# A change to a kernel

A Trainium2 kernel in raw Bass. Each change is traced through the code before it is run; then its result is given, and at the end why.

## The inputs

From the reference program:

~~~python
D_MODEL = 2048
BATCH = 1
SEQ = 256
DEPTH = 2
HEAD_DIM = 128
ATTN_WIDTH = D_MODEL // 2
N_HEADS_A = ATTN_WIDTH // HEAD_DIM
IDX_HEADS = 16
IDX_DIM = 64
INDEX_TOPK = 256
Q_BLOCK = 128
REL_BUCKETS = 32
REL_MAX_DIST = 128
CONV_CH = D_MODEL // 2
CONV_WIDTH = 31
POOL_WINDOWS = (2, 4, 8, 16)
POOL_GROUPS = len(POOL_WINDOWS)
POOL_CH = D_MODEL // POOL_GROUPS
N_GROUPS = 4
EXPERTS_PER_GROUP = 4
N_EXPERTS = N_GROUPS * EXPERTS_PER_GROUP
EXPERT_FF = D_MODEL // 4
INNER_TOPK = 2
IN_SPLITS = (ATTN_WIDTH, HEAD_DIM, HEAD_DIM, IDX_HEADS * IDX_DIM, IDX_DIM, IDX_HEADS, 2 * CONV_CH)
IN_WIDTH = sum(IN_SPLITS)
MIX_WIDTH = ATTN_WIDTH + CONV_CH
N_EVEN = (DEPTH + 1) // 2
N_ODD = DEPTH // 2
NORM_EPS = 1e-6
kernel_name = "dsa_conformer_pool_hmoe_hybrid"
_drawn_inputs = setup_inputs
def setup_inputs(seed: int = 0) -> dict:
    key = jax.random.key(seed)
    ks = jax.random.split(key, 24)
    def nrm(k, shape, scale):
        return jax.random.normal(k, shape, jnp.float32) * scale
    def gain(k, shape):
        return 1.0 + 0.05 * jax.random.normal(k, shape, jnp.float32)
    return {
        "x": nrm(ks[0], (BATCH, SEQ, D_MODEL), 1.0),
        "rel_bias": nrm(ks[1], (REL_BUCKETS, N_HEADS_A), 0.5),
        "mix_norm_e": gain(ks[2], (N_EVEN, D_MODEL)),
        "w_in_e": nrm(ks[3], (N_EVEN, D_MODEL, IN_WIDTH), D_MODEL ** -0.5),
        "q_norm_e": gain(ks[4], (N_EVEN, HEAD_DIM)),
        "k_norm_e": gain(ks[5], (N_EVEN, HEAD_DIM)),
        "conv_w_e": nrm(ks[6], (N_EVEN, CONV_WIDTH, CONV_CH), CONV_WIDTH ** -0.5),
        "conv_b_e": nrm(ks[7], (N_EVEN, CONV_CH), 0.02),
        "conv_ln_g_e": gain(ks[8], (N_EVEN, CONV_CH)),
        "conv_ln_b_e": nrm(ks[9], (N_EVEN, CONV_CH), 0.02),
        "w_out_e": nrm(ks[10], (N_EVEN, MIX_WIDTH, D_MODEL), MIX_WIDTH ** -0.5),
        "mix_norm_o": gain(ks[11], (N_ODD, D_MODEL)),
        "pool_w_o": nrm(ks[12], (N_ODD, POOL_GROUPS, POOL_CH, POOL_CH), POOL_CH ** -0.5),
        "pool_scale_o": gain(ks[13], (N_ODD, D_MODEL)),
        "ffn_norm": gain(ks[14], (DEPTH, D_MODEL)),
        "router_group_w": nrm(ks[15], (DEPTH, D_MODEL, N_GROUPS), D_MODEL ** -0.5),
        "router_group_b": nrm(ks[16], (DEPTH, N_GROUPS), 0.01),
        "router_expert_w": nrm(ks[17], (DEPTH, D_MODEL, N_EXPERTS), D_MODEL ** -0.5),
        "router_expert_b": nrm(ks[18], (DEPTH, N_EXPERTS), 0.01),
        "w_gate": nrm(ks[19], (DEPTH, N_EXPERTS, D_MODEL, EXPERT_FF), D_MODEL ** -0.5),
        "w_up": nrm(ks[20], (DEPTH, N_EXPERTS, D_MODEL, EXPERT_FF), D_MODEL ** -0.5),
        "w_down": nrm(ks[21], (DEPTH, N_EXPERTS, EXPERT_FF, D_MODEL), EXPERT_FF ** -0.5),
    }
def setup_inputs(seed=0):
    import zlib
    import numpy as np
    out = dict(_drawn_inputs(seed))
    spreads = {}
    factors = {'q_norm_e': 2.822,
     'k_norm_e': 2.755,
     'conv_ln_b_e': 3.107,
     'router_group_b': 3.613,
     'router_expert_b': 4.706}
    for name, (base, spread) in spreads.items():
        noise = np.random.default_rng([zlib.crc32(name.encode()), seed]).standard_normal(out[name].shape)
        drawn = base * np.exp(spread * noise) if base else spread * noise
        out[name] = __import__('jax').numpy.asarray(drawn.astype(out[name].dtype))
    for name, factor in factors.items():
        out[name] = (out[name] * factor).astype(out[name].dtype)
    return out
~~~

## The kernel

This version passes the check below. Parts that the changes do not touch are left out, as marked.

~~~python
from contextlib import ExitStack
import numpy as np
import concourse.bass as bass
from concourse import mybir
ALU = mybir.AluOpType
ACT = mybir.ActivationFunctionType
F32 = mybir.dt.float32
I32 = mybir.dt.int32
F32R = mybir.dt.float32r
X = mybir.AxisListType.X
P = 128
D = 2048
SEQ = 256
NT = SEQ // P
KC = D // P
# ... lines 16 to 20 left out
CC = CCH // P
PAD = TAPS - 1
WINDOWS = (2, 4, 8, 16)
NG, EPG = 4, 4
# ... lines 25 to 35 left out
GG0 = 3408
KVW = 256
IKW = 80
RING = 6
BLK = 4 * 512
HALF = BLK // 2
SPLITS = 4
ROUND = NG * EPG * 12
PASS_BLOCKS = EPG * 12
UNITS = [(0, "g"), (0, "u"), (1, "g"), (0, "d"), (1, "u"), (2, "g"), (1, "d"), (2, "u"), (3, "g"), (2, "d"),
# ... lines 46 to 51 stand in the diff
CW_ROWS = TAPS * CC
CW_HALF = CW_ROWS // 2
def mixer0_jobs():
    jobs = [("kvi", (0, 1)), ("iq0", (4, 5)), ("kT", (6,)), ("iq1", (0, 1)), ("flip", (2, 3, 4, 5))]
    jobs += [(f"il{i}", (6 + i % 2,)) for i in range(12)]
    jobs += [("a0", (2, 3)), ("g0", (4, 5)), ("q0", (0, 1)), ("q1", (2, 3))]
    jobs += [(f"qT{i}", ((6, 7, 0, 1)[i],)) for i in range(4)]
    jobs += [("lg0", (6, 7)), ("lg1", (0, 1, 2, 3)), ("a1", (4, 5)), ("g1", (6, 7))]
    jobs += [(f"pT{i}", (i % 4,)) for i in range(6)]
    jobs += [(f"oT{i}", ((2, 3, 0, 1)[i],)) for i in range(4)]
# ... lines 62 to 66 left out
BANKS = dict(JOBS)
# ... lines 68 to 73 left out
    before = [n for n, banks in JOBS[:JOB_AT[name]] if bank in banks]
# ... lines 75 to 80 left out
def build(nc, a):
    x_in, out = a["x"], a["out"]
    ctx = ExitStack()
    with ctx:
# ... lines 85 to 88 left out
        x_sb = sb("x_sb", [P, NT, D])
        xn = sb("xn", [P, NT * D])
        split_hi = sb("split_hi", [P, SPLITS, HALF], F32R)
        split_lo = sb("split_lo", [P, SPLITS, HALF], F32R)
        cat = sb("cat", [P, 4 * D], F32R)
# ... lines 94 to 107 left out
        before = const_sb[:, P:2 * P]
# ... lines 109 to 114 left out
        def cut(at, *shape):
            n = int(np.prod(shape))
            assert at + n <= WORK, (at, n)
            flat = work[:, at:at + n]
            if len(shape) == 2:
                flat = flat.rearrange("p (a b) -> p a b", b=shape[1])
            if len(shape) == 3:
                flat = flat.rearrange("p (a b c) -> p a b c", b=shape[1], c=shape[2])
            return flat, at + n
        GAIN_AT = CC * (PAD + SEQ) + CC * SEQ
        gain, _ = cut(GAIN_AT, D)
# ... lines 126 to 162 left out
            return [cat[:, at + i * a * b:at + (i + 1) * a * b].rearrange("p (a b) -> p a b", b=b) for i in range(2)]
        hT = cat_cut(0, KC, SEQ)
        convT = cat_cut(0, CC, SEQ)
        attnT = cat_cut(2 * D, HEADS, SEQ)
        dT = cat_cut(0, KC, SEQ)
        hgT = cat_cut(0, KC, P)
        actT = cat_cut(2 * D, FC, P)
        y = [cat[:, (2 + i) * D:(3 + i) * D] for i in range(2)]
        scale_bc, o2 = cut(8020, D)
# ... lines 172 to 177 stand in the diff
        pick, o3 = cut(o3, NT, P)
        comb_now, o3 = cut(o3, NT, EPG)
        comb_slot, o3 = cut(o3, EPG)
        lgt, o3 = cut(o3, NT, 20)
        oneh, o3 = cut(o3, NT, NG)
        sel1, o3 = cut(o3, NT, NG)
        sel2, o3 = cut(o3, NT, NG)
        t4a, o3 = cut(o3, NT, NG)
        t4b, o3 = cut(o3, NT, NG)
# ... lines 187 to 196 left out
        assert o3 <= GAIN_AT
# ... lines 198 to 201 left out
        npass_i = sb("npass_i", [P, 4], I32)
        ps = ctx.enter_context(nc.psum_tensor("ps", [P, 8, 512], F32))
# ... lines 204 to 216 left out
        x_stored = sem("x_stored")
# ... lines 218 to 221 left out
        x_ready = sem("x_ready")
# ... lines 223 to 272 left out
        gain_in = sem("gain_in")
        tap_made = sem("tap_made")
        diag_done = sem("diag_done")
        gained = sem("gained")
        squared = sem("squared")
        pooled_hi = sem("pooled_hi")
        pool_in = [sem(f"pool_in{s}") for s in range(NG)]
        moe = []
        for l in range(2):
            moe.append({n: sem(f"{n}_{l}") for n in (
# ... lines 283 to 289 stand in the diff
        def in_block(kq, col, n):
            return lambda slot: [(ring[:, slot, 0:4 * n].rearrange("p (k n) -> p k n", k=4),
                                  w_in[:, 4 * kq:4 * kq + 4, col:col + n])]
        def kvi_block(kq):
            def parts(slot):
                out = []
                for h in range(2):
                    rows = slice(4 * kq + 2 * h, 4 * kq + 2 * h + 2)
                    mid, end = h * HALF + 2 * KVW, h * HALF + 2 * (KVW + IKW)
                    out.append((ring[:, slot, h * HALF:mid].rearrange("p (k n) -> p k n", k=2), w_in[:, rows, K0:K0 + KVW]))
                    out.append((ring[:, slot, mid:end].rearrange("p (k n) -> p k n", k=2), w_in[:, rows, IK0:IK0 + IKW]))
# ... lines 301 to 323 left out
        def unit_done(eng, l, p, e, kind):
            eng.wait_ge(moe[l]["used"], p * (2 * PASS_BLOCKS) + (8 * (UNITS.index((e, kind)) + 1) + SPLITS))
# ... lines 326 to 346 left out
        def _(sp):
            for t in range(NT):
                sp.dma_start(x_sb[:, t, :], x_in[0, t * P:(t + 1) * P, :]).then_inc(x_loaded[t], 16)
            sp.dma_start(gain, a["mix_norm_e"].partition_broadcast(P)).then_inc(gain_in, 16)
            def small_loads():
                for dst, name in ((rel_sb, "rel_bias"), (one_hot, "one_hot")):
                    sp.dma_start(dst, a[name]).then_inc(rows_in, 16)
                row = lambda name, n: a[name][0].rearrange("(c p) -> c p", p=P)
                for at, src, n in ((V_CB, row("conv_b_e", CC), CC), (V_LG, row("conv_ln_g_e", CC), CC),
                                   (V_LB, row("conv_ln_b_e", CC), CC), (V_QN, a["q_norm_e"], 1),
                                   (V_KN, a["k_norm_e"], 1)):
                    sp.dma_start(vec_rows[at:at + n, 0, :], src).then_inc(rows_in, 16)
                taps = a["conv_w_e"][0].rearrange("w (c p) -> (w c) p", p=P)
                for h in range(2):
                    sp.dma_start(vec_rows[0:CW_HALF, 1 + h, :], taps[h * CW_HALF:(h + 1) * CW_HALF, :]).then_inc(rows_in, 16)
                for l in range(2):
                    sp.dma_start(router_w[:, l, :, 0:NG], a["router_group_w"][l].rearrange("(p k) g -> p k g", k=KC)) \
                        .then_inc(const_in, 16)
                    sp.dma_start(router_w[:, l, :, NG:20], a["router_expert_w"][l].rearrange("(p k) g -> p k g", k=KC)) \
                        .then_inc(const_in, 16)
                    sp.dma_start(router_b[:, l, 0:NG], a["router_group_b"][l:l + 1, :].partition_broadcast(P)) \
                        .then_inc(const_in, 16)
                    sp.dma_start(router_b[:, l, NG:20], a["router_expert_b"][l:l + 1, :].partition_broadcast(P)) \
                        .then_inc(const_in, 16)
            for b, parts in enumerate(mixer_blocks):
# ... lines 372 to 374 left out
                if b >= RING:
                    sp.wait_ge(mixer_lo, 2 * (b - RING + 1))
                for dst, src in parts(s):
                    sp.dma_start(dst, src).then_inc(mixer_in[s], 16)
            def load_moe(l, g, j):
                sp.dma_start(ring[:, moe_slot(l, j):moe_slot(l, j) + 1, :], moe_source(l, g, j)) \
                    .then_inc(moe[l]["in"][moe_slot(l, j)], 16)
            def stream_round(l, base):
                split = moe[l]["lo"]
                with sp.Fori(0, NG - 1) as g:
                    for j in range(RING, PASS_BLOCKS):
                        sp.wait_ge(split, g * (2 * PASS_BLOCKS) + 2 * (base + j - RING + 1))
                        if UNITS[j // 4] == (0, "d") and j % 4 == 0:
                            sp.sem_inc(down_started, 1)
                        load_moe(l, g, j)
                    for j in range(RING):
                        sp.wait_ge(split, g * (2 * PASS_BLOCKS) + 2 * (base + PASS_BLOCKS + j - RING + 1))
                        load_moe(l, g + 1, j)
                for j in range(RING, PASS_BLOCKS):
                    sp.wait_ge(split, 2 * ((NG - 1) * PASS_BLOCKS + base + j - RING + 1))
                    load_moe(l, NG - 1, j)
            for l in range(2):
                for j in range(RING):
                    owner = MOE0[l] + j - RING
                    if l == 0:
                        sp.wait_ge(mixer_lo, 2 * (owner + 1))
                    elif owner < POOL0:
                        sp.wait_ge(moe[0]["lo"], splits_more + 2 * (owner - MOE0[0] + 1))
                    else:
                        sp.wait_ge(pool_lo, 2 * (owner - POOL0 + 1))
                    load_moe(l, 0, j)
                stream_round(l, 0)
                sp.wait_ge(moe[l]["route_done"], 1)
                more = sp.value_load(npass_i[0:1, 2 * l + 1:2 * l + 2], min_val=0, max_val=NG)
                with sp.If(more > 0):
                    for j in range(RING):
                        sp.wait_ge(moe[l]["lo"], 2 * (ROUND + j - RING + 1))
                        load_moe(l, 0, j)
                    stream_round(l, ROUND)
                if l == 0:
                    splits_more = more * (2 * PASS_BLOCKS)
                    for g in range(NG):
                        sp.wait_ge(moe[0]["lo"], splits_more + 2 * (ROUND - RING + g + 1))
# ... lines 418 to 426 stand in the diff
                pool.wait_ge(sq_done, NT * (i + 1))
                nc.gpsimd.tensor_scalar(meansq[:, i], sumsq[:, i], 1.0 / D, EPS, ALU.mult, ALU.add) \
                    .then_inc(ms_done, 1)
                pool.wait_ge(ms_done, i + 1)
                nc.gpsimd.tensor_tensor(rstd[:, i], meansq[:, i], minus_half[:, 0:NT], ALU.pow) \
                    .then_inc(rstd_done, 1)
            def head_root(n, dst, tmp, src, width):
                nc.gpsimd.tensor_scalar(tmp, src, 1.0 / HD, EPS, ALU.mult, ALU.add).then_inc(head_ms, 1)
                pool.wait_ge(head_ms, n + 1)
                nc.gpsimd.tensor_tensor(dst, tmp, minus_half[:, 0:width], ALU.pow).then_inc(head_rs, 1)
# ... lines 437 to 442 left out
            def convolve(c, first, last):
# ... lines 444 to 448 left out
                for w in range(first, last):
# ... lines 450 to 455 left out
                    step(nc.gpsimd.tensor_tensor(conv[:, c, :], tap_out[:, w % 2, :], before, ALU.add))
# ... lines 457 to 460 left out
            for i in range(2):
                convolve(POOL_CHUNKS[0], 16 * i, (16, TAPS)[i])
                for t in range(NT):
                    pool.wait_ge(hsq_done, NT * i + t + 1)
                    heads = slice(4 * i, 4 * i + 4)
                    head_root(1 + NT * i + t, hrs[:, t, heads], hms[:, t, heads], hsq[:, t, heads], 4)
            convolve(POOL_CHUNKS[1], 0, TAPS)
            for n in range(SHARED_TAPS):
                c, w = SHARED_CHUNKS[n % 2], n // 2
                pool.wait_ge(tap_made, n + 1)
                if w:
                    pool.wait_ge(pool_step, steps[0] - 1)
                before = conv[:, c, :] if w else vec_sb[:, V_CB + c:V_CB + c + 1].to_broadcast([P, SEQ])
# ... lines 474 to 482 stand in the diff
                return nc.scalar.activation(out, in_, ACT.Copy, scale=scale)
            act.dma_start(const_sb[:], a["const"]).then_inc(ident_in, 16)
            def norm(i):
                if i:
                    act.wait_ge(x_ready, i)
                else:
                    act.wait_ge(x_loaded[1], 16)
                nc.scalar.activation(xn[:, D:2 * D], x_sb[:, 1, :], ACT.Square,
                                     accum_out=sumsq[:, i, 1:2]).then_inc(sq_done, 1)
# ... lines 492 to 498 left out
            def split_to(end):
                for u in range(at[0], end):
# ... lines 501 to 505 left out
                    copy(split_hi[:, u % SPLITS, 0:n], raw_half(b % RING, u % 2, n)).then_inc(mixer_hi, 1)
                at[0] = end
            def split_past(name, more):
                split_to(STREAM_END[name] + more)
            for q in range(8):
                t, kq = q // 4, q % 4
                act.wait_ge(xT_done, q + 1)
                copy(hT[0][:, 4 * kq:4 * kq + 4, t * P:(t + 1) * P],
# ... lines 514 to 516 left out
            copy(vec_sb[:, 0:V_LG], ps[:, 2, 0:V_LG])
            copy(vec_sb[:, V_LG:V_QN], ps[:, 2, V_LG:V_QN], 0.5)
            copy(vec_sb[:, V_QN:V_ROWS], ps[:, 2, V_QN:V_ROWS])
            copy(cw_sb[:], ps[:, 2, 64:64 + CW_ROWS], 0.5).then_inc(vec_out, 1)
            act.wait_ge(vec_done, 2)
            copy(bias_row, ps[0:HEADS, 3, :]).then_inc(vec_out, 1)
# ... lines 523 to 526 left out
            copy(v_sb, ps[:, 0:2, P:2 * P])
            for h in range(2):
                copy(ik2[:, :, h * ID:(h + 1) * ID], ps[:, 0:2, KVW:KVW + ID])
            copy(iw_sb, ps[:, 0:2, KVW + ID:KVW + IKW], IH ** -0.5 * ID ** -0.5).then_inc(kvi_out, 1)
# ... lines 531 to 539 left out
            copy(kT, ps[:, 6, 0:SEQ], vec_sb[:, V_KN:V_KN + 1])
            copy(ikT, ps[:, 6, SEQ:2 * SEQ]).then_inc(kT_out, 1)
            def iq_copy(i):
                wait_job(f"iq{i}")
                first = BANKS[f"iq{i}"][0]
                copy(iqT[:, 4 * i:4 * i + 4, :].rearrange("p c s -> p (c s)"),
# ... lines 546 to 550 left out
            copy(bias_sb.rearrange("p h s -> p (h s)"), ps[:, 2:6, :].rearrange("p b n -> p (b n)")).then_inc(bias_out, 1)
# ... lines 552 to 574 left out
            for i in range(4):
# ... lines 576 to 579 left out
                copy(qT[:, 4 * hq:4 * hq + 4, t * P:(t + 1) * P],
# ... lines 581 to 589 left out
            for t, lg in enumerate((logits0, bias_sb)):
                split_past("a1", 3 + 2 * t)
                act.wait_ge(prob_step, t + 1)
                for h in range(HEADS):
                    last = copy(lg[:, h, :], lg[:, h, :], srec[:, t, h:h + 1])
                last.then_inc(prob_done, 1)
            for i in range(6):
# ... lines 597 to 600 left out
                copy(dst, ps[:, BANKS[f"pT{i}"][0], :]).then_inc(pT_out, 1)
            split_past("g1", 2)
            for i in range(4):
                t, hq = i // 2, i % 2
                wait_job(f"oT{i}")
                copy(attnT[0][:, 4 * hq:4 * hq + 4, t * P:(t + 1) * P],
# ... lines 607 to 611 left out
            for n in range(SHARED_TAPS):
# ... lines 613 to 615 left out
                copy(products[n % 4], uT[:, c, w:w + SEQ], cw_sb[:, w * CC + c:w * CC + c + 1]).then_inc(tap_made, 1)
# ... lines 617 to 619 left out
            for h in range(2):
                act.wait_ge(ln_step, 2 + h)
                half = slice(4 * h, 4 * h + 4)
                nc.scalar.activation(vsq[:, half, :], conv[:, half, :], ACT.Square).then_inc(squared, 1)
            split_past("wa3", 4)
            def hi_of_conv(j):
                act.wait_ge(conv_done, j + 1)
                copy(convT[0][:, 2 * j:2 * j + 2, :], conv[:, 2 * j:2 * j + 2, :]).then_inc(conv_hi, 1)
# ... lines 628 to 641 left out
            def moe_act(l):
                m = moe[l]
                norm(1 if l == 0 else 3)
                for q in range(0, 8, 2):
                    t, kq = q // 4, q % 4
                    act.wait_ge(xT_done, 8 * (1 + l) + q + 1)
                    copy(hT32[:, 4 * kq:4 * kq + 4, t * P:(t + 1) * P], ps[:, q, :].rearrange("p (k s) -> p k s", k=4)) \
                        .then_inc(xT_out, 1)
                def split(p, first, last):
                    for u in range(first, last):
                        if u % 2 == 0:
                            act.wait_ge(m["in"][moe_slot(l, u // 2)],
                                        p * (16 * PASS_BLOCKS // RING) + 16 * (u // 2 // RING + 1))
                        act.wait_ge(m["used"], p * (2 * PASS_BLOCKS) + (u + 1))
                        copy(split_hi[:, u % SPLITS, :], raw_half(moe_slot(l, u // 2), u % 2)).then_inc(m["hi"], 1)
                split(0, 0, 4)
# ... lines 658 to 661 left out
                act.wait_ge(m["route_done"], 1)
# ... lines 663 to 666 left out
                def slots_hi(p, q):
                    act.wait_ge(m["gathered"], p * 4 + (q + 1))
                    copy(hgT[0][:, 4 * q:4 * q + 4, :], ps[:, GATHER_BANK[q], :].rearrange("p (k s) -> p k s", k=4)) \
# ... lines 670 to 672 left out
                def y_hi():
                    for b in range(4):
                        copy(y[0][:, b * 512:(b + 1) * 512], ps[:, BANK_Y + b, :]).then_inc(m["y_hi"], 1)
                def one_pass(p, first_pass=False):
                    def turned(e):
                        act.wait_ge(m["actT_done"], p * EPG + (e + 1))
                        copy(actT[0], ps[:, BANK_T, :].rearrange("p (k s) -> p k s", k=FC)).then_inc(m["actT_hi"], 1)
                    def tanh(e):
                        unit_done(act, l, p, e, "g")
                        nc.scalar.activation(th_gate[:, e % 2, :], ps[:, e % 2, :], ACT.Tanh, scale=0.5) \
                            .then_inc(m["th_gate_done"], 1)
# ... lines 684 to 698 stand in the diff
                        if e < EPG - 1:
                            split(p, gate + 12, gate + 20)
                    split(p, gate + 12, 92)
                    for q in range(3):
                        slots_hi(p + 1, q)
                    turned(EPG - 1)
                    split(p, 92, 94)
                    slots_hi(p + 1, 3)
                    split(p, 94, 96)
                more = act.value_load(npass_i[0:1, 2 * l + 1:2 * l + 2], min_val=0, max_val=NG)
                n = act.value_load(npass_i[0:1, 2 * l:2 * l + 1], min_val=NG, max_val=2 * NG)
                one_pass(0, True)
                with act.Fori(1, n) as p:
                    one_pass(p)
                unit_done(act, l, more + (NG - 1), EPG - 1, "d")
                y_hi()
            moe_act(0)
            norm(2)
            for u in range(2 * NG):
                if u == SPLITS:
                    for i in range(8):
                        act.wait_ge(dT_done, i + 1)
                        copy(dT[0][:, 2 * i:2 * i + 2, :], ps[:, i, :].rearrange("p (c s) -> p c s", c=2)).then_inc(pooled_hi, 1)
# ... lines 722 to 726 left out
                copy(split_hi[:, u % SPLITS, :], raw_half((POOL0 + u // 2) % RING, u % 2)).then_inc(pool_hi, 1)
            moe_act(1)
        @block.vector
        def _(dve):
# ... lines 731 to 739 left out
            def norm(i, permuted):
                if i:
                    dve.wait_ge(x_ready, i)
                else:
                    dve.wait_ge(x_loaded[0], 16)
                stt(out=xn[:, 0:D], in0=x_sb[:, 0, :], scalar=1.0, in1=x_sb[:, 0, :], op0=ALU.mult, op1=ALU.mult,
# ... lines 746 to 751 left out
                for t in range(NT):
                    dst, src, by = xn[:, t * D:(t + 1) * D], x_sb[:, t, :], gain
# ... lines 754 to 757 left out
            def low(dst, full, hi):
                return tt(dst, full, hi.bitcast(F32), ALU.subtract)
            def split_channels():
                for q in range(8):
                    t, kq = q // 4, q % 4
                    at = (slice(None), slice(4 * kq, 4 * kq + 4), slice(t * P, (t + 1) * P))
# ... lines 764 to 776 left out
            def convolve(first, last):
                for n in range(first, last):
                    c, w = conv_ops[n]
                    tap = cw_sb[:, w * CC + c:w * CC + c + 1]
                    if w == 0:
                        ts(conv[:, c, :], uT[:, c, 0:SEQ], tap, vec_sb[:, V_CB + c:V_CB + c + 1], ALU.mult, ALU.add) \
                            .then_inc(conv_step, 1)
                    else:
                        dve.wait_ge(conv_step, n - 1)
                        stt(out=conv[:, c, :], in0=uT[:, c, w:w + SEQ], scalar=tap, in1=conv[:, c, :],
                            op0=ALU.mult, op1=ALU.add).then_inc(conv_step, 1)
            at = [0, 0]
            taps_open = [DVE_TAPS // 2]
            def split_to(end, taps=0):
                for u in range(at[0], end):
# ... lines 792 to 795 left out
                    more = min(taps, taps_open[0] - at[1])
                    convolve(at[1], at[1] + more)
                    at[1] += more
                at[0] = end
            def split_past(name, more, taps=0):
                split_to(STREAM_END[name] + more, taps)
            def gated_input(i):
# ... lines 803 to 805 left out
                stt(out=uT[:, 4 * i:4 * i + 4, PAD:PAD + SEQ], in0=th_glu, scalar=1.0,
                    in1=ps[:, first:first + 2, :].rearrange("p b (c s) -> p (b c) s", s=SEQ),
                    op0=ALU.add, op1=ALU.mult).then_inc(u_done, 1)
                dve.wait_ge(u_done, i + 1)
            def normalise_q(i):
                for t in range(NT):
                    dve.wait_ge(qsq_done, NT * i + t + 1)
                    nc.vector.tensor_reduce(hsq[:, t, 4 * i:4 * i + 4],
                                            qn[:, t, 512 * i:512 * i + 512].rearrange("p (h d) -> p h d", h=4),
                                            X, ALU.add).then_inc(hsq_done, 1)
# ... lines 816 to 831 left out
            for i in range(12):
# ... lines 833 to 836 left out
                for m, h in enumerate(heads):
# ... lines 838 to 840 left out
                    last = stt(out=score[:, t, 0:S], in0=il_relu[:, i % 2, m * S:(m + 1) * S], scalar=iw_sb[:, t, h:h + 1],
                               in1=causal[:, SEQ - S:SEQ] if start else score[:, t, 0:S], op0=ALU.mult, op1=ALU.add)
# ... lines 843 to 866 left out
            for t in range(NT):
                S = (t + 1) * P
                stt(out=picked[:, t, 0:S], in0=picked[:, t, 0:S], scalar=NEG, in1=causal[:, SEQ - S:SEQ],
                    op0=ALU.add, op1=ALU.add).then_inc(topk_step, 1)
            split_past("q0", 1)
            dve.wait_ge(topk_step, n + 4)
            for t, (dst, src) in enumerate(((logits0, bias_sb[:, :, P:SEQ]), (bias_sb, bias_sb))):
                S = (t + 1) * P
                tt(dst, src, picked[:, t, 0:S].unsqueeze(1).to_broadcast([P, HEADS, S]), ALU.add).then_inc(logit_step, 1)
# ... lines 876 to 884 left out
            for t, (flat, lg) in enumerate(((flat0, logits0), (flat1, bias_sb))):
                wait_job(f"lg{t}")
                first, end = BANKS[f"lg{t}"][0], BANKS[f"lg{t}"][-1] + 1
                src = ps[:, first:end, :].rearrange("p b n -> p (b n)")
                stt(out=flat, in0=src, scalar=HD ** -0.5, in1=flat, op0=ALU.mult, op1=ALU.add).then_inc(logit_step, 1)
# ... lines 890 to 899 left out
            for i in range(4):
                t, hq = i // 2, i % 2
                part = (slice(None), slice(4 * hq, 4 * hq + 4), slice(t * P, (t + 1) * P))
# ... lines 903 to 909 left out
            def add_x(n, t, bank):
                cols = x_sb[:, t, n * 512:(n + 1) * 512]
                tt(cols, ps[:, bank, :], cols, ALU.add).then_inc(x_added, 1)
# ... lines 913 to 929 left out
            ts(rvar, ps[:, BANKS["var"][0], 0:NT], 1.0 / CCH, EPS, ALU.mult, ALU.add).then_inc(ln_step, 1)
# ... lines 931 to 940 left out
            def silu(j):
                dve.wait_ge(th_conv_done, j + 1)
                two = conv[:, 2 * j:2 * j + 2, :]
                stt(out=two, in0=th_conv[:, 2 * j:2 * j + 2, :], scalar=1.0, in1=two, op0=ALU.add, op1=ALU.mult) \
                    .then_inc(conv_done, 1)
            def lo_of_conv(j):
                dve.wait_ge(conv_hi, j + 1)
                two = slice(2 * j, 2 * j + 2)
# ... lines 949 to 967 left out
            tick_off().then_inc(x_ready, 1)
            dve.wait_ge(const_in, 16 * 8)
            def moe_dve(l):
                m = moe[l]
                norm(1 if l == 0 else 3, True)
                turned_channels(1 + l)
                def split(p, first, last):
                    for u in range(first, last):
                        dve.wait_ge(m["hi"], p * (2 * PASS_BLOCKS) + (u + 1))
                        low(split_lo[:, u % SPLITS, :], raw_half(moe_slot(l, u // 2), u % 2), split_hi[:, u % SPLITS, :]) \
                            .then_inc(m["lo"], 1)
                split(0, 0, 4)
# ... lines 980 to 993 left out
                chain(tt(lgt, src, router_b[:, l, :].unsqueeze(1).to_broadcast([P, NT, 20]), ALU.add))
# ... lines 995 to 999 left out
                chain(nc.vector.tensor_reduce(col(1), ex_g, X, ALU.add))
# ... lines 1001 to 1006 left out
                chain(nc.vector.tensor_reduce(el, prod.rearrange("p t (g e) -> p t e g", g=NG), X, ALU.add))
                first_max(sel1, el, col(3))
                chain(stt(out=t4b, in0=sel1, scalar=NEG, in1=el, op0=ALU.mult, op1=ALU.add))
# ... lines 1010 to 1012 left out
                chain(tt(sel1, sel1, sel2, ALU.add))
                dve.wait_ge(m["exp_out"], 2)
                chain(tt(wgt, ex_e, sel1, ALU.mult))
                chain(nc.vector.tensor_reduce(col(5), wgt, X, ALU.add))
# ... lines 1017 to 1027 left out
                chain(stt(out=rank_in[:, :, 0:NG], in0=rank, scalar=1.0, in1=oneh, op0=ALU.add, op1=ALU.mult))
                chain(ts(rank_in[:, :, NG:2 * NG], rank_in[:, :, 0:NG], -1.0 - P, None, ALU.add))
                chain(ts(rank_in[:, :, 0:NG], rank_in[:, :, 0:NG], -1.0, None, ALU.add))
# ... lines 1031 to 1033 left out
                chain(nc.vector.tensor_copy(npass_i[:, 2 * l + 1:2 * l + 2], cnt[:, 1:2]))
                chain(ts(cnt[:, 2:3], cnt[:, 1:2], float(NG), None, ALU.add))
                chain(nc.vector.tensor_copy(npass_i[:, 2 * l:2 * l + 1], cnt[:, 2:3]))
                tick_off().then_inc(m["x_moved"], 1)
                tick_off().then_inc(m["route_done"], 1)
# ... lines 1039 to 1043 left out
                def slots_lo(p, q):
                    dve.wait_ge(m["slots_hi"], p * 4 + (q + 1))
                    part = (slice(None), slice(4 * q, 4 * q + 4))
                    low(hgT[1][part], ps[:, GATHER_BANK[q], :].rearrange("p (k s) -> p k s", k=4), hgT[0][part]) \
                        .then_inc(m["gather_out"], 1)
                def y_lo(p, b):
                    dve.wait_ge(m["y_hi"], p * 4 + (b + 1))
                    cols = slice(b * 512, (b + 1) * 512)
                    low(y[1][:, cols], ps[:, BANK_Y + b, :], y[0][:, cols]).then_inc(m["y_lo"], 1)
                def add_y(p, i):
                    t, b = i // 4, i % 4
                    dve.wait_ge(m["scattered"], p * 8 + (i + 1))
                    cols = x_sb[:, t, b * 512:(b + 1) * 512]
                    tt(cols, ps[:, BANK_Y + b, :], cols, ALU.add).then_inc(m["x_moved"], 1)
# ... lines 1058 to 1060 left out
                def one_pass(p, first_pass=False):
                    def gate(e):
                        dve.wait_ge(m["th_gate_done"], p * EPG + (e + 1))
                        stt(out=gated[:, e % 2, :], in0=th_gate[:, e % 2, :], scalar=1.0, in1=ps[:, e % 2, :],
                            op0=ALU.add, op1=ALU.mult).then_inc(m["gated_done"], 1)
                    def times_up(e):
                        dve.wait_ge(m["gated_done"], p * EPG + (e + 1))
                        dve.wait_ge(m["misc_out"], p + 1)
                        unit_done(dve, l, p, e, "u")
                        by_j = lambda t: t.rearrange("p (j k) -> p j k", k=FC)
                        stt(out=act.rearrange("p (k j) -> p j k", k=FC), in0=by_j(gated[:, e % 2, :]),
                            scalar=comb_slot[:, e:e + 1], in1=by_j(ps[:, 2, :]), op0=ALU.mult, op1=ALU.mult) \
                            .then_inc(m["act_done"], 1)
                    def turned_lo(e):
                        dve.wait_ge(m["actT_hi"], p * EPG + (e + 1))
                        low(actT[1], ps[:, BANK_T, :].rearrange("p (k s) -> p k s", k=FC), actT[0]).then_inc(m["actT_out"], 1)
# ... lines 1077 to 1087 stand in the diff
                    split(p, 16, 20)
                    times_up(0)
                    for e in range(1, EPG):
                        at = 8 * UNITS.index((e, "g"))
                        split(p, at + 4, at + 10)
                        turned_lo(e - 1)
                        split(p, at + 10, at + 12)
                        if e == 1:
                            dve.wait_ge(m["misc_done"], p + 1)
                            pick_tokens(p + 1)
                        split(p, at + 12, at + 13)
                        gate(e)
                        if e < EPG - 1:
                            split(p, at + 13, at + 28)
                            times_up(e)
                    split(p, at + 13, 92)
                    times_up(EPG - 1)
                    for q in range(3):
                        slots_lo(p + 1, q)
                    turned_lo(EPG - 1)
                    split(p, 92, 94)
                    slots_lo(p + 1, 3)
                    split(p, 94, 96)
                more = dve.value_load(npass_i[0:1, 2 * l + 1:2 * l + 2], min_val=0, max_val=NG)
                n = dve.value_load(npass_i[0:1, 2 * l:2 * l + 1], min_val=NG, max_val=2 * NG)
                one_pass(0, True)
                with dve.Fori(1, n) as p:
# ... lines 1115 to 1120 stand in the diff
                tick_off().then_inc(x_ready, 1)
            moe_dve(0)
            norm(2, False)
            dve.wait_ge(scale_in, 32)
            def pool_split(u):
                dve.wait_ge(pool_hi, u + 1)
                low(split_lo[:, u % SPLITS, :], raw_half((POOL0 + u // 2) % RING, u % 2), split_hi[:, u % SPLITS, :]) \
                    .then_inc(pool_lo, 1)
            for u in range(SPLITS):
                pool_split(u)
# ... lines 1131 to 1134 left out
            for i in range(8):
# ... lines 1136 to 1143 left out
                cols = x_sb[:, t, g * 512:(g + 1) * 512]
                tt(cols, mixed[:, i % 2, :], cols, ALU.add).then_inc(mix_step, 1)
            dve.wait_ge(mix_step, 16)
            tick_off().then_inc(x_ready, 1)
            moe_dve(1)
        @block.tensor
        def _(pe):
# ... lines 1151 to 1162 left out
            def turn_x(i, n):
                for q in range(8):
# ... lines 1165 to 1167 left out
                    for k in range(4 * kq, 4 * kq + 4):
                        last = turn(ps[:, q, (k % 4) * P:(k % 4 + 1) * P], xn[:, t * D + k * P:t * D + (k + 1) * P])
# ... lines 1170 to 1181 left out
            def pick_parts(parts, *index):
                return [part[index] for part in parts]
            ALL = slice(None)
# ... lines 1185 to 1192 left out
            def channels_job(name, between=lambda q: None):
                start_job(name)
                for q in range(8):
                    between(q)
                    w = next_unit(2, 512)
                    for k in range(2):
                        first, end = q == 0 and k == 0, q == 7 and k == 1
                        for c in range(4):
                            last = product(ps[:, BANKS[name][c // 2], (c % 2) * SEQ:(c % 2 + 1) * SEQ],
                                           pick_parts(w, ALL, k, slice(c * P, (c + 1) * P)), pick_parts(hT, ALL, 2 * q + k),
                                           first and c % 2 == 0, end, skip_group_check=True)
                    last.then_inc(mixer_used, 1)
            def tokens_job(name, between=lambda q: None):
                start_job(name)
                for q in range(8):
                    between(q)
                    w = next_unit(2, 512)
                    for k in range(2):
                        for t, b in enumerate(BANKS[name]):
                            last = product(ps[:, b, :], pick_parts(hT, ALL, 2 * q + k, slice(t * P, (t + 1) * P)),
                                           pick_parts(w, ALL, k), q == 0 and k == 0, q == 7 and k == 1)
                    last.then_inc(mixer_used, 1)
            def kvi_job():
                start_job("kvi")
                for q in range(8):
# ... lines 1218 to 1221 left out
                    for k in range(2):
                        first, end = q == 0 and k == 0, q == 7 and k == 1
                        for t in range(NT):
                            h = pick_parts(hT, ALL, 2 * q + k, slice(t * P, (t + 1) * P))
                            product(ps[:, t, 0:KVW], h, pick_parts(kv, ALL, k), first, end, skip_group_check=True)
                            last = product(ps[:, t, KVW:KVW + IKW], h, pick_parts(ki, ALL, k), False, end,
                                           skip_group_check=True)
                    last.then_inc(mixer_used, 1)
            def out_job(name, parts, between=lambda q: None):
                start_job(name)
                for q in range(4):
                    between(q)
                    w = next_unit(2, 512)
                    for k in range(2):
                        for t, b in enumerate(BANKS[name]):
                            last = product(ps[:, b, :], pick_parts(parts, ALL, 2 * q + k, slice(t * P, (t + 1) * P)),
# ... lines 1238 to 1255 left out
            def indexer(i):
# ... lines 1257 to 1259 left out
                for m, h in enumerate(heads):
                    rows = slice((h % 2) * ID, (h % 2 + 1) * ID)
# ... lines 1262 to 1376 left out
            def moe_pe(l):
                m = moe[l]
                pe.sem_inc(m["used"], SPLITS)
# ... lines 1380 to 1391 left out
                def gather(p, quads=range(4)):
                    pe.wait_ge(m["pick_ready"], p + 1)
                    for q in quads:
                        if q >= 2:
                            pe.wait_ge(m["gather_out"], p * 4 + (q - 1))
                        for k in range(4 * q, 4 * q + 4):
                            for t in range(NT):
                                last = mm(ps[:, GATHER_BANK[q], (k % 4) * P:(k % 4 + 1) * P],
                                          xn[:, t * D + k * P:t * D + (k + 1) * P], pick[:, t, :],
                                          start=(t == 0), stop=(t == NT - 1))
# ... lines 1402 to 1413 stand in the diff
                    last.then_inc(m["scattered"], 1)
                def one_pass(p, first_pass=False):
                    unit_no = [0]
                    def weights(k, n):
                        u = unit_no[0]
                        unit_no[0] += 1
                        pe.wait_ge(m["lo"], p * (2 * PASS_BLOCKS) + (u + 1))
                        return unit(u % SPLITS, k, n)
                    def project(bank, between=lambda q: None):
                        for q in range(8):
                            w = weights(2, 512)
                            for k in range(2):
                                last = product(ps[:, bank, :], pick_parts(hgT, ALL, 2 * q + k), pick_parts(w, ALL, k),
                                               q == 0 and k == 0, q == 7 and k == 1)
                            last.then_inc(m["used"], 1)
                            between(q)
                    def turn_act(e):
                        pe.wait_ge(m["act_done"], p * EPG + (e + 1))
                        if e == 0:
                            pe.wait_ge(m["misc_out"], p + 1)
                        for k in range(FC):
                            last = turn(ps[:, BANK_T, k * P:(k + 1) * P], act[:, k * P:(k + 1) * P])
# ... lines 1436 to 1443 stand in the diff
                                for n in range(2):
                                    last = product(ps[:, BANK_Y + 2 * half + n, :], pick_parts(actT, ALL, k),
                                                   pick_parts(w, ALL, n), e == 0 and k == 0, e == EPG - 1 and k == FC - 1)
# ... lines 1447 to 1456 stand in the diff
                                last = mm(ps[:, BANK_T, SEQ:SEQ + EPG], pick[:, t, :], comb_now[:, t, :],
                                          start=(t == 0), stop=(t == NT - 1))
                            last.then_inc(m["misc_done"], 1)
                    for e, kind in UNITS:
                        if kind == "g":
                            project(e % 2, (lambda q: turn_act(e - 1) if q == 5 else None) if e else beside_first)
                        elif kind == "u":
                            project(BANK_U, (lambda q: None) if e else (lambda q: beside_first(8 + q)))
                            if e == EPG - 1:
                                gather(p + 1, range(3))
                                turn_act(e)
                                gather(p + 1, range(3, 4))
                        else:
                            down(e)
                more = pe.value_load(npass_i[0:1, 2 * l + 1:2 * l + 2], min_val=0, max_val=NG)
                n = pe.value_load(npass_i[0:1, 2 * l:2 * l + 1], min_val=NG, max_val=2 * NG)
                one_pass(0, True)
# ... lines 1474 to 1480 stand in the diff
            for c in range(KC):
                bank, off, g = c // 2, (c % 2) * SEQ, c // 4
                mm(ps[:, bank, off:off + SEQ], xn[:, c * P:(c + 1) * P], band[:, 0, g * SEQ:(g + 1) * SEQ],
                   start=True, stop=False)
                last = mm(ps[:, bank, off + P:off + SEQ], xn[:, D + c * P:D + (c + 1) * P],
                          band[:, 1, g * SEQ + P:(g + 1) * SEQ], start=False, stop=True)
                if c % 2:
                    last.then_inc(dT_done, 1)
            for g in range(NG):
# ... lines 1490 to 1492 left out
                for t in range(NT):
                    for h in range(2):
                        w = unit((2 * g + h) % SPLITS, 2, 512)
                        for k in range(2):
                            last = product(ps[:, 2 * g + t, :], pick_parts(dT, ALL, 4 * g + 2 * h + k, slice(t * P, (t + 1) * P)),
# ... lines 1498 to 1502 left out
    before = (i[:, None] < i[None, :]).astype(np.float32)
# ... lines 1504 to 1521 left out
def kernel(**inputs):
# ... lines 1523 to 1529 left out
    aps["out"] = nc.dram_tensor("out_0", (1, SEQ, D), F32, kind="ExternalOutput").ap()
# ... lines 1531 to 1533 left out
~~~

## The check

Each version is built for the chip and then run in the instruction-level simulator with its race detector on. The run must end, and the outputs must be finite and agree with the reference within bounds. A version can fail by a data race, a semaphore race, a deadlock, NaN or inf, wrong values, a read of memory that it has not written, or a refusal by the build. The simulator fills memory that was never written with NaN and refuses most reads of bytes that still belong to an earlier tile. The race detector takes semaphore waits and drains, with what follows from them, as order. Queue order serves between TensorE's matmuls and transposes, except in the row-tile case below; on another engine it does not order a compute instruction's write after an earlier compute instruction's read, whatever the distance. It also counts as data races, when nothing orders them, two engines on one PSUM bank and 32-partition quadrant, reads included; two matmuls from different row tiles of one tiling mode into one bank and quadrant; and two Pool instructions in which different Q7 cores both read or both write the same 16 partitions, the cores being counted from each operand's start partition. A wait on an engine's compute instruction covers its earlier compute instructions. Most reads of SBUF or PSUM bytes last written under another tensor's name are refused, padding included.

## Change 1, to the kernel above

~~~diff
--- before.py
+++ after.py
@@ -46,6 +46,7 @@
          (3, "u"), (3, "d")]
 BANK_U, BANK_T, BANK_Y = 2, 3, 4
 GATHER_BANK = (0, 1, 0, 1)
+SCATTER_AT = (1, 3, 5, 7, 9, 11, 13, 14)
 NPASS = 2 * NG + 1
 V_CB, V_LG, V_LB, V_QN, V_KN = 0, CC, 2 * CC, 3 * CC, 3 * CC + 1
 V_ROWS = 3 * CC + 2
@@ -172,6 +173,9 @@
         band, o2 = cut(o2, NT, 4 * SEQ)
         mixed, o2 = cut(o2, 2, 512)
         hT32, _ = cut(8020, KC, SEQ)
+        STAGES = 3
+        stage, end = cut(GAIN_AT + D, STAGES, 512)
+        assert end <= 8020
         th_gate, o3 = cut(0, 2, 512)
         gated, o3 = cut(o3, 2, 512)
         act, o3 = cut(o3, 512)
@@ -283,7 +287,7 @@
                 "router_done", "route_step", "exp_out", "exp_in", "rank_done", "route_done", "pick_ready", "gathered", "gather_out",
                 "rank_in", "misc_done", "misc_out", "th_gate_done", "gated_done", "act_done",
                 "actT_done", "actT_out", "slots_hi",
-                "actT_hi", "y_hi", "y_lo", "scattered", "x_moved", "hi", "lo", "used")})
+                "actT_hi", "staged", "y_hi", "y_lo", "scattered", "x_moved", "hi", "lo", "used")})
             moe[l]["in"] = [sem(f"moe_in{l}_{s}") for s in range(RING)]
         w_in = a["w_in_e"][0].rearrange("(p k) n -> p k n", k=KC)
         w_out = a["w_out_e"][0].rearrange("(c p) n -> p c n", p=P)
@@ -418,9 +422,13 @@
                         sp.dma_start(ring[:, (POOL0 + g) % RING, :].rearrange("p (k n) -> p k n", k=4),
                                      a["pool_w_o"][0, g].rearrange("(k p) n -> p k n", p=P)) \
                             .then_inc(pool_in[g], 16)
-            sp.wait_ge(x_ready, 4)
-            sp.dma_start(out[0].rearrange("(t p) d -> p t d", p=P), x_sb[:]).then_inc(x_stored, 16)
-            sp.wait_ge(x_stored, 16)
+                else:
+                    for i in range(8):
+                        t, b = i // 4, i % 4
+                        sp.wait_ge(moe[1]["x_moved"], more * 8 + (8 * (NG - 1) + i + 2))
+                        cols = slice(b * 512, (b + 1) * 512)
+                        sp.dma_start(out[0, t * P:(t + 1) * P, cols], x_sb[:, t, cols]).then_inc(x_stored, 16)
+            sp.wait_ge(x_stored, 16 * 8)
         @block.gpsimd
         def _(pool):
             def root(i):
@@ -474,9 +482,21 @@
                 step(nc.gpsimd.tensor_tensor(conv[:, c, :], products[n % 4], before, ALU.add))
             pool.wait_ge(ln_step, 4)
             nc.gpsimd.tensor_tensor(rstd_conv, rvar, minus_half[:, 0:NT], ALU.pow).then_inc(ln_pool, 1)
+            def add_passes(l):
+                m = moe[l]
+                pool.wait_ge(m["route_done"], 1)
+                n = pool.value_load(npass_i[0:1, 2 * l:2 * l + 1], min_val=NG, max_val=2 * NG)
+                with pool.Fori(1, n) as p:
+                    for i in range(8):
+                        t, b = i // 4, i % 4
+                        pool.wait_ge(m["staged"], (p - 1) * 8 + (i + 1))
+                        cols = x_sb[:, t, b * 512:(b + 1) * 512]
+                        nc.gpsimd.tensor_tensor(cols, stage[:, i % STAGES, :], cols, ALU.add).then_inc(m["x_moved"], 1)
             root(1)
+            add_passes(0)
             root(2)
             root(3)
+            add_passes(1)
         @block.scalar
         def _(act):
             def copy(out, in_, scale=1.0):
@@ -684,15 +704,24 @@
                     if not first_pass:
                         split(p, 0, 4)
                         y_hi()
-                    split(p, 4, 11)
-                    tanh(0)
-                    split(p, 11, 16)
+                    for u in range(4, 19):
+                        split(p, u, u + 1)
+                        if not first_pass and u - 3 in SCATTER_AT:
+                            i = SCATTER_AT.index(u - 3)
+                            act.wait_ge(m["scattered"], (p - 1) * 8 + (i + 1))
+                            if i == 0:
+                                act.wait_ge(m["x_moved"], (p - 1) * 8 + 1)
+                            if i >= STAGES:
+                                act.wait_ge(m["x_moved"], (p - 1) * 8 + (i - STAGES + 2))
+                            copy(stage[:, i % STAGES, :], ps[:, BANK_Y + i % 4, :]).then_inc(m["staged"], 1)
+                        if u == 10:
+                            tanh(0)
                     act.wait_ge(m["misc_done"], p + 1)
                     copy(pickT[:], ps[:, BANK_T, 0:NT * P].rearrange("p (t s) -> p t s", t=NT))
                     copy(comb_slot, ps[:, BANK_T, NT * P:NT * P + EPG]).then_inc(m["misc_out"], 1)
                     for e in range(1, EPG):
                         gate = 8 * UNITS.index((e, "g"))
-                        split(p, 16 if e == 1 else gate - 4, gate + 10)
+                        split(p, 19 if e == 1 else gate - 4, gate + 10)
                         turned(e - 1)
                         split(p, gate + 10, gate + 12)
                         tanh(e)
@@ -1077,11 +1106,8 @@
                     if not first_pass:
                         split(p, 0, 4)
                     for i in range(12):
-                        if not first_pass:
-                            if i < 4:
-                                y_lo(p - 1, i)
-                            else:
-                                add_y(p - 1, i - 4)
+                        if not first_pass and i % 2 == 0 and i < 8:
+                            y_lo(p - 1, i // 2)
                         split(p, 4 + i, 5 + i)
                         if i == 8:
                             gate(0)
@@ -1115,6 +1141,7 @@
                     one_pass(p)
                 for b in range(4):
                     y_lo(more + (NG - 1), b)
+                dve.wait_ge(m["x_moved"], more * 8 + (8 * (NG - 1) + 1))
                 for i in range(8):
                     add_y(more + (NG - 1), i)
                 dve.wait_ge(m["x_moved"], n * 8 + 1)
@@ -1402,12 +1429,14 @@
                         last.then_inc(m["gathered"], 1)
                 pe.wait_ge(m["route_done"], 1)
                 gather(0)
-                def scatter(p, i):
+                def scatter(p, i, last_pass=False):
                     t, b = i // 4, i % 4
                     if t == 0:
                         pe.wait_ge(m["y_lo"], p * 4 + (b + 1))
+                    elif last_pass:
+                        pe.wait_ge(m["x_moved"], p * 8 + (b + 2))
                     else:
-                        pe.wait_ge(m["x_moved"], p * 8 + (b + 2))
+                        pe.wait_ge(m["staged"], p * 8 + (b + 1))
                     for part in range(2):
                         last = mm(ps[:, BANK_Y + b, :], pickT[:, t, :], y[part][:, b * 512:(b + 1) * 512],
                                   start=part == 0, stop=part == 1)
@@ -1436,8 +1465,8 @@
                         last.then_inc(m["actT_done"], 1)
                     def down(e):
                         pe.wait_ge(m["actT_out"], p * EPG + (e + 1))
-                        if e == 0:
-                            pe.wait_ge(m["x_moved"], p * 8 + 1)
+                        if e == 0 and not first_pass:
+                            pe.wait_ge(m["staged"], p * 8)
                         for k in range(FC):
                             for half in range(2):
                                 w = weights(2, 512)
@@ -1447,10 +1476,9 @@
                                 last.then_inc(m["used"], 1)
                     pe.wait_ge(m["gather_out"], p * 4 + 4)
                     def beside_first(u):
-                        i = u - 1 if u < 5 else u - 4
-                        if not first_pass and (1 <= u < 5 or 8 <= u < 12):
-                            scatter(p - 1, i)
-                        if u == 12:
+                        if not first_pass and u in SCATTER_AT:
+                            scatter(p - 1, SCATTER_AT.index(u))
+                        if u == 15:
                             for t in range(NT):
                                 turn(ps[:, BANK_T, t * P:(t + 1) * P], pick[:, t, :])
                             for t in range(NT):
@@ -1474,7 +1502,7 @@
                 with pe.Fori(1, n) as p:
                     one_pass(p)
                 for i in range(8):
-                    scatter(more + (NG - 1), i)
+                    scatter(more + (NG - 1), i, True)
             moe_pe(0)
             pe.wait_ge(xn_done, NT * 3)
             pe.wait_ge(scale_in, 32)
~~~

### Trace

**Step 1. Hunks in order.**
- `SCATTER_AT` lists eight unit numbers.
- `stage` takes three 512-column slots of `work` from `GAIN_AT + D`.
- Semaphore `staged` is added per layer.
- SP's one final store becomes eight, each waiting on `moe[1]["x_moved"]`.
- Pool gains `add_passes(l)`, which adds `stage` into `x_sb` and increments `x_moved`.
- ACT's splits 4..18 interleave with copies of banks 4..7 into `stage`; `tanh(0)` stays after split 10; the e=1 split starts at 19.
- DVE drops the in-loop `add_y`, spaces out `y_lo`, and waits on `x_moved` before its final adds.
- PE's `scatter` waits on `staged` inside the loop and on `x_moved` at the end; `down(0)` waits on `staged`; scatters move to `SCATTER_AT`; the pick turn moves from u=12 to u=15.

**Step 2. Space and legality of `stage`.** CC=8 and PAD=30, so GAIN_AT = 8·286 + 8·256 = 4336. `gain` spans 4336..6384 and `stage` spans 6384..7920, below the asserted 8020. `assert o3 <= GAIN_AT` keeps the MoE scratch below it; `hT32` and `scale_bc` start at 8020. Cuts made in lines 126 to 162 are left out; the printed lines show no MoE tensor in that range. ACT reads PSUM and writes fp32 SBUF. The Pool add has only SBUF operands, which suits the Trainium skill's PSUM rule that GpSimd cannot touch PSUM. Every slot is written by ACT before Pool's `staged` wait lets it be read. The total semaphore count is not visible.

**Step 3. Are `x_moved` values consistent with two producers?** DVE's tick gives 1, before `route_done`. Pool waits for `route_done`, then runs p=1..n-1, giving 8(n-1) increments. With n = more+4, DVE's new wait is `more*8 + 8*3 + 1` = 8(n-1)+1, exactly tick plus Pool. Only then do DVE's eight adds follow, ending at 8n+1, as `n*8 + 1` requires. For n=4 these are 25 and 33; for n=8, 57 and 65. Pool and DVE increments never overlap, so no threshold can be met by the wrong producer.

**Step 4. Can a `stage` slot be overwritten while Pool reads it?** In pass p, copy i≥3 waits for (p-1)·8+i-1. That is the tick, the earlier passes' adds, and this pass's adds 0..i-3, so slot i%3 is free. For i=0 the wait is (p-1)·8+1, meaning all earlier adds; this also frees slots 1 and 2, last used by copies 7 and 5. At p=1 it needs only the tick. ACT's waits settle the reuse.

**Step 5. Pool against itself on `x_sb`.** Add i of pass p+1 touches the columns of add i of pass p. Its `staged` wait follows ACT's i=0 wait on all of pass p's adds, so a semaphore chain orders them. All operands start at partition 0, so each core stays in its own partitions. Other accesses: DVE's final adds follow the new wait, and ACT's and DVE's later norms follow `x_ready`. ACT's norm read before the MoE loop precedes its own `staged` copies through semaphores, because PE's transposes depend on it.

**Step 6. Do PE, ACT and DVE deadlock at p=1?** `split(u)` needs unit u-4 used. ACT copies scatter i after split `SCATTER_AT[i]+3`, and PE scatters right after unit `SCATTER_AT[i]`.
- i=0: ACT has hi 4; PE finishes unit 1 using splits 0 and 1; `y_lo` 0 comes before DVE's split 4. Progress.
- i=1: after unit 3, needs `y_lo` 1 at DVE trip 2, after hi 5. ACT issued hi 6 before waiting.
- i=2 and i=3: need `y_lo` after hi 7 and hi 9; ACT has 8 and 10.
- i=4: after unit 9, waits for `staged` (p-1)·8+1, long done; ACT has hi 12.
- i=6 and i=7: after units 13 and 14; ACT has hi 16 and 17.

DVE's `gate(0)` sits after split 12. Its tanh follows ACT's split 10 and copy 3, before hi 11, so no circle forms.

**Step 7. The moved pick turn.** Unit 15 needs lo 15, DVE's trip 11. ACT reaches the `misc_done` wait after split 18, which needs only unit 14. DVE's split 19 waits for ACT's hi 19, issued after `misc_out`, and neither waits on lo 19 to get there. `times_up(0)` needs units through 15. ACT then splits 19..25 and calls `turned(0)`; split 25 needs unit 21, after which PE calls `turn_act(0)`. `pickT` is rewritten after `misc_done`, which follows scatter 7 at u=14 on PE. The order holds without a cycle.

**Step 8. Waits lost with DVE's in-loop `add_y`.** Does `y_lo` now overwrite `y[1]` while PE still scatters from it? `y_lo(p-1)` waits for `y_hi`, which ACT issues after waiting on all eight `scattered` of pass p-1; those scatters read the old `y`. Closed. Next, `y[0]` starts at column 2D, as does `actT`: is `actT` written over live `y[0]`? `turned(0)` on ACT follows the i=7 `scattered` wait, and DVE's `actT[1]` write waits for `actT_hi`. Each scatter with t=0 followed `y_lo`, so DVE's read of `y[0]` is also finished.

**Step 9. PSUM banks 4..7.** A t=0 scatter follows `y_lo`, which follows `y_hi`, so both readers are done. A t=1 scatter waits for `staged` of that bank. `down(0)` waits for 8p, equal to all of pass p's copies. The first pass has no such wait, but PE's `route_done` wait already follows the tick that used to guard it. In the final call, t=1 waits for 8(n-1)+b+2, DVE's add b. No two engines share a bank unordered.

**Step 10. SP stores.** In the `else` branch `more` is layer 1's. Store i waits for 8(n-1)+i+2, met by DVE's add i, and reads just those columns. Eight stores give 128, the last wait. The weight stream is fully issued first, so SP's later waits starve no one. All 256 rows and 2048 columns are covered. The Trainium skill warns about shared DMA semaphores, but here only the full sum is awaited.

**Step 11. Weighing.** The riskiest new access is Pool's read-modify-write of `x_sb` across passes, closed by ACT's `if i == 0` wait on `x_moved`. What remains uncertain is unseen use of `work` columns 6384..7920 and the semaphore total. No fault follows from the printed lines, so the forecast is that the version passes.

Verdict before the run: it passes the check (chance of passing: 84 in 100).

### Result

The version passed the check.

## Why change 1 passed

A near version deadlocked:

~~~text
DeadlockException: Deadlock detected!
simulate(): machine quiescent with 8 timeline(s) still parked — deadlock:
  Core 0: PE waits for ACT, ACT waits for PE.
  The program has branches, so an instruction said to be still to come may never run.
  Core 0: PE is stuck at I-10918 (RegisterAlu, just before kernel.py:1206): staged_0 (Sem198) is 7 and must be >= 8. ACT I-3356 (Activation, kernel.py:503) adds 1 on each pass of its loop, and ACT is stuck in that loop at I-3508; 6 more instructions would add to it.
[cut]
~~~

From that version to this one:

~~~diff
--- before.py
+++ after.py
@@ -707,6 +707,6 @@
                     for u in range(4, 19):
                         split(p, u, u + 1)
-                        if not first_pass and u - 2 in SCATTER_AT:
-                            i = SCATTER_AT.index(u - 2)
+                        if not first_pass and u - 3 in SCATTER_AT:
+                            i = SCATTER_AT.index(u - 3)
                             act.wait_ge(m["scattered"], (p - 1) * 8 + (i + 1))
                             if i == 0:
~~~

It holds because ACT makes all eight copies in every looped pass. The easiest place to break it is the index match inside `for u in range(4, 19):`. With `u - 3 in SCATTER_AT`, where `SCATTER_AT = (1, 3, 5, 7, 9, 11, 13, 14)`, the copies fall at u = 4, 6, 8, 10, 12, 14, 16, 17. All eight are inside the range, the first at its lower edge. So `staged` reaches 8 when p = 1, and PE's `pe.wait_ge(m["staged"], p * 8)` in `down(0)` passes.

The near version had `u - 2`, which puts copy 0 at u = 3, before the range starts. Seven copies remain. The message agrees: `staged_0` "is 7 and must be >= 8", and I-3356 plus "6 more instructions" is seven adders. PE's stop is likely the `down(0)` wait, since at p = 1 a scatter needs at most 4. ACT likely stops at split 28, which needs unit 24, the first unit of `down(0)`; the message says "ACT waits for PE" and places ACT at I-3508.

The rule comes from code and message: a wait needs increments that add up to at least its threshold.

On a chip. No chip run of this version is shown, and a pass in the simulator leaves that open.

The trace in hindsight. Step 6 decided it: it places copy i after split `SCATTER_AT[i]+3` and gives hi 4 for i=0, hi 16 and 17 for the last two. It did not test those numbers against `range(4, 19)`, which is where the near version failed, so the key risk was met but not named.

Step 8 is false in "after waiting on all eight `scattered` of pass p-1". ACT's trip p-1 waits on `(p - 1) * 8 + (i + 1)` with that trip's index, so `y_hi` for pass p-1 follows the scatters of pass p-2; the closure stands with that index.

Steps 2 and 11 left `work` columns 6384 to 7920 and the semaphore total open, on left-out lines; the pass settles both for the simulator. Step 5 leaned on left-out transpose lines.

To carry over. When a change spreads work over loop trips by matching an offset index against a list, check that every listed entry falls inside the loop's range, and that the increments add up to at least each waiter's threshold.
